# A change to a kernel

A Trainium2 kernel in Tile for eight cores. Each change is traced through the code before it is run; then its result is given, and at the end why.

## The inputs

From the reference program:

~~~python
D_MODEL = 1024
BATCH = 1
SEQ = 2048
DEPTH = 1
CHUNK = 64
Q_BLOCK = 128
A_HEADS = 4
A_DH = D_MODEL // 16
B_HEADS = 8
B_DH = D_MODEL // 16
IDX_HEADS = 16
IDX_DH = 64
TOPK_MAX = 256
D_FF = 4 * D_MODEL
EPS = 1e-6
D_MIX = A_HEADS * 2 * A_DH + B_HEADS * B_DH
IN_SIZES = (A_HEADS * 2 * A_DH, A_HEADS * 2 * A_DH, A_HEADS * 2 * A_DH,
            B_HEADS * B_DH, B_DH, B_DH,
            IDX_HEADS * IDX_DH, IDX_DH, IDX_HEADS)
N_IN = sum(IN_SIZES)
kernel_name = "hybrid_diffattn_dsa_adaln_block"
_drawn_inputs = setup_float32
def setup_float32(seed: int = 0) -> dict:
    key = jax.random.key(0)
    ks = jax.random.split(key, 16)
    nrm = jax.random.normal
    f32 = jnp.float32
    return {
        "x": nrm(ks[0], (BATCH, SEQ, D_MODEL), f32),
        "c": nrm(ks[1], (BATCH, D_MODEL), f32),
        "norm1_g": 1.0 + 0.02 * nrm(ks[2], (DEPTH, D_MODEL), f32),
        "norm2_g": 1.0 + 0.02 * nrm(ks[3], (DEPTH, D_MODEL), f32),
        "w_ada": nrm(ks[4], (DEPTH, D_MODEL, 6 * D_MODEL), f32) * D_MODEL ** -0.5,
        "b_ada": 0.02 * nrm(ks[5], (DEPTH, 6 * D_MODEL), f32),
        "w_in": nrm(ks[6], (DEPTH, D_MODEL, N_IN), f32) * D_MODEL ** -0.5,
        "lam_q1": 0.1 * nrm(ks[7], (DEPTH, A_DH), f32),
        "lam_k1": 0.1 * nrm(ks[8], (DEPTH, A_DH), f32),
        "lam_q2": 0.1 * nrm(ks[9], (DEPTH, A_DH), f32),
        "lam_k2": 0.1 * nrm(ks[10], (DEPTH, A_DH), f32),
        "subln_g": 1.0 + 0.02 * nrm(ks[11], (DEPTH, 2 * A_DH), f32),
        "w_out": nrm(ks[12], (DEPTH, D_MIX, D_MODEL), f32) * D_MIX ** -0.5,
        "w_ff1": nrm(ks[13], (DEPTH, D_MODEL, D_FF), f32) * D_MODEL ** -0.5,
        "w_ff2": nrm(ks[14], (DEPTH, D_FF, D_MODEL), f32) * D_FF ** -0.5,
        "final_g": 1.0 + 0.02 * nrm(ks[15], (D_MODEL,), f32),
    }
def setup_float32(seed=0):
    import zlib
    import numpy as np
    out = dict(_drawn_inputs(seed))
    spreads = {}
    factors = {'norm2_g': 10.555,
     'lam_q1': 37.576,
     'lam_k1': 59.432,
     'lam_q2': 33.307,
     'lam_k2': 53.107,
     'subln_g': 7.725,
     'final_g': 7.947}
    for name, (base, spread) in spreads.items():
        noise = np.random.default_rng([zlib.crc32(name.encode()), seed]).standard_normal(out[name].shape)
        drawn = base * np.exp(spread * noise) if base else spread * noise
        out[name] = __import__('jax').numpy.asarray(drawn.astype(out[name].dtype))
    for name, factor in factors.items():
        out[name] = (out[name] * factor).astype(out[name].dtype)
    return out
def setup_inputs():
    return {k: jnp.asarray(v).astype(jnp.bfloat16) for k, v in setup_float32(0).items()}
~~~

## The kernel

This version passes the check below. Parts that the changes do not touch are left out, as marked.

~~~python
import numpy as np
import ml_dtypes
from statistics import NormalDist
import concourse.bass as bass
from concourse import mybir
F32 = mybir.dt.float32
BF = mybir.dt.bfloat16
F16 = mybir.dt.float16
OP = mybir.AluOpType
AF = mybir.ActivationFunctionType
NEG = -1.0e17
BIGM = float(2 ** 40)
TOPK = 256
EPS = 1e-6
# ... lines 15 to 18 left out
def _tables():
# ... lines 20 to 24 left out
    cm = np.zeros((8, 128, 512), np.float32)
    nm = np.zeros((8, 128, 2, 512), np.float32)
    pt = np.zeros((8, 128, 16), np.float32)
# ... lines 28 to 55 left out
    sia = np.zeros((128, 4, 2, 64), np.float32)
    sib = np.zeros((128, 8, 64), np.float32)
# ... lines 58 to 68 left out
def kernel(tc, ins, outs):
    nc = tc.nc
    G8 = [list(range(8))]
    T = {k: nc.inline_tensor(v, name="ct_" + k) for k, v in _tables().items()}
    x, out = ins["x"], outs[0]
    w_in, w_out, w_ff1, w_ff2 = ins["w_in"], ins["w_out"], ins["w_ff1"], ins["w_ff2"]
    KB = 1024
    vg = nc.dram_tensor("vg", [8, 128, 2 * 581], BF)
    with tc.sbuf_pool(name="big", bufs=1) as big, tc.sbuf_pool(name="cst", bufs=1) as cst, \
            tc.sbuf_pool(name="rot", bufs=3) as rot, \
            tc.psum_pool(name="ps", bufs=1) as ps:
        R_A, R_B, R_C, R_D, R_E = 0, 64 * KB, 128 * KB, 144 * KB, 175 * KB
        def bt(shape, dt, off, name, bufs=1):
            return big.tile(shape, dt, name=name, tag=name, offset=off, bufs=bufs)
        def p3(shape, dt, name):
            return ps.tile(shape, dt, name=name, tag="s3", bufs=3, offset=0)
        def p2(shape, dt, name):
            return ps.tile(shape, dt, name=name, tag="s2", bufs=2, offset=0)
        def pmi(shape, dt, name):
            return ps.tile(shape, dt, name=name, tag="m", bufs=1, offset=14336)
        def pac(shape, dt, name):
            return ps.tile(shape, dt, name=name, tag="a", bufs=1, offset=12288)
        def pa3(name):
            return ps.tile([128, 3, 512], F32, name=name, tag="a3", bufs=1, offset=8192)
        def after(inst, dep):
            tc.add_manual_dep(inst.ins, dep.ins.name,
# ... lines 95 to 114 left out
        idb, ones = cb[:, 0:128], cb[:, 128:256]
        sia = cb[:, 256:768].rearrange("p (h i q) -> p h i q", h=4, i=2)
        sib = cb[:, 768:1280].rearrange("p (h q) -> p h q", h=8)
        idf, m8, i16 = cf[:, 0:128], cf[:, 128:136], cf[:, 136:152]
        pt = cst.tile([128, 16], F32, name="pt")
        e16 = cst.tile([16, 128], F16, name="e16")
        cm = cst.tile([128, 512], BF, name="cm")
# ... lines 122 to 129 left out
        rT = cst.tile([128, 31], F32, name="rT")
# ... lines 131 to 134 left out
        nc.vector.reciprocal(out=ce[:], in_=ce[:])
# ... lines 136 to 138 left out
        for cc in range(6):
# ... lines 140 to 145 left out
        def gather(dst, src, pat=None):
            with tc.collective(replica_groups=G8, shared_outs=[dst], sems=1) as cc:
                pat = pat or ("R p f -> S R p f" if dst.space == bass.MemoryType.DRAM else "R p f -> S p R f")
                inc = cc.remote_dma_broadcast_einops(dst, src, remote_sem=cc.sems[0], repeat=pat)
                cc.wait_inc(cc.sems[0], inc, acquire=[dst])
# ... lines 151 to 155 left out
        mh = cst.tile([128, 8], F32, name="mh")
# ... lines 157 to 161 left out
        onesf = cst.tile([128, 128], F32, name="onesf")
# ... lines 163 to 169 left out
        xT = bt([128, 8, 256], BF, R_D, "xT")
        for dq in range(2):
            px = p3([128, 4, 256], BF, "px")
            for d4 in range(4):
                for t in range(2):
                    dc = dq * 4 + d4
# ... lines 176 to 178 left out
        for dq in range(2):
# ... lines 180 to 182 left out
        sh1, g1m, sh2, g2m = mod[:, 0:8], mod[:, 16:24], mod[:, 24:32], mod[:, 40:48]
# ... lines 184 to 189 left out
        i_ = nc.sync.dma_start(out=pt[:], in_=T["pt"][bass.ds(pid, 1), :, :].rearrange("a p k -> (a p) k"))
        after(i_, iA1)
        i_ = nc.sync.dma_start(out=e16[:], in_=T["e16"][:])
        after(i_, iA1)
        nm = cst.tile([128, 2, 512], BF, name="nm")
        i_ = nc.sync.dma_start(out=nm[:], in_=T["nm"][bass.ds(pid, 1), :, :, :].rearrange("a p e k -> (a p) e k"))
        kg = bt([128, 9, 2048], F16, R_B, "kg")
        qa = bt([128, 16, 256], F16, R_B + 36864 + 18592, "qa")
        after(i_, iA1)
        hT = bt([128, 8, 256], F16, R_D + 4 * KB, "hT")
        for dc in range(8):
# ... lines 201 to 216 left out
        kscr2 = cst.tile([128, 1], F32, name="kscr2")
        iK0 = nc.gpsimd.tensor_copy(out=kscr[:], in_=kgi[:, 7, 255:256])
        for c0, c1 in ((AK, AK + 512), (BK, BK + 128), (AV, AV + 512), (AQ, AQ + 512), (BQ, BQ + 512)):
# ... lines 220 to 226 left out
        lv = cst.tile([128, 2, 64], F32, name="lv")
        lvb = cst.tile([128, 4, 64], BF, name="lvb")
# ... lines 229 to 232 left out
        for mq in range(4):
# ... lines 234 to 236 left out
            for hh in range(2):
                src = pq[hh * 64:hh * 64 + 64, :].rearrange("p (m j s q) -> p m j s q", m=2, j=4, s=2)
# ... lines 239 to 271 left out
        with tc.collective(replica_groups=G8, shared_outs=kdst, sems=2) as cc:
            incs = []
            for n, (m0, m1) in enumerate(((0, 4), (4, 9))):
                incs.append(cc.remote_dma_broadcast_einops(kdst[n], kloc[:, m0:m1, :].rearrange("p m (j i) -> p (m j) i", j=4),
                                                           remote_sem=cc.sems[n], repeat="R p a i -> S p a R i"))
# ... lines 277 to 279 left out
        sc = [bt([128, 1024], F32, R_C, "sc0"), bt([128, 2048], F32, R_C + 4096, "sc1")]
        s16 = [bt([128, 1024], F16, O_16, "s160"), bt([128, 2048], F16, O_16 + 2048, "s161")]
        cnt_e = [0]
        def index(t):
# ... lines 284 to 286 left out
            for g in range(2 * t + 2):
                acc = pac([128, 512], F32, "acc")
                jjs = [0, 1] if g <= 2 * t else [1]
                for u in range(4):
                    rels, evs = [], []
                    for jj in jjs:
                        j = 2 * t + jj
                        S = p3([128, 2, 512], F32, "S")
# ... lines 295 to 304 left out
                    first = True
                    for j, rel in rels:
                        for sf in range(2):
# ... lines 308 to 310 left out
                            i_ = nc.tensor.matmul(acc[ct * 32:ct * 32 + 32, :], lhsT=lw, rhs=rel[:, sf, :],
                                                  start=(u == 0), stop=(u == 3), tile_position=(0, ct * 32))
                            if first:
                                after(i_, evs[-1])
                                first = False
                dst = sc[t][:, g * 512:g * 512 + 512]
# ... lines 317 to 322 left out
                else:
                    dst = dst[64:128, :]
# ... lines 325 to 340 left out
        vt = bt([128, 16, 581], BF, R_B + 36864, "vt")
# ... lines 342 to 346 left out
        def st(name, n=2, dt=F32):
            return cst.tile([128, n], dt, name=name)
        junk = bt([128, 2048], F16, R_C + 12288, "junk")
        sel, okk = [], []
        def topk(t):
# ... lines 352 to 372 left out
            for rd in range(ROUNDS):
# ... lines 374 to 377 left out
                if rd > 0:
                    nc.vector.tensor_scalar(out=tmp[:], in0=c[:], scalar1=cp[:], scalar2=0.001, op0=OP.subtract, op1=OP.add)
                    nc.vector.reciprocal(out=tmp[:], in_=tmp[:])
# ... lines 381 to 384 left out
                nc.vector.tensor_tensor(out=tcur[:], in0=tcur[:], in1=step[:], op=OP.add)
            rk, bb, vv, m16, oh = k1("rk"), k1("bb"), k1("vv"), k1("m16", 16), k1("oh", 16)
            zt = bt([128, n], F32, R_A + 52480 + (6144 if t == 0 else 0), "zt%d" % t)
            sl = bt([128, n], BF, R_D + (16 + 2 * t) * KB, "sel%d" % t)
            sel.append(sl)
            nc.vector.tensor_scalar(out=junk[:, 0:n], in0=sc[t][:], scalar1=tcur[:], scalar2=0.0,
                                    op0=OP.is_le, op1=OP.add, accum_out=rk[:])
            nc.vector.tensor_tensor(out=bb[:], in0=tcur[:], in1=sig[:], op=OP.subtract)
            nc.vector.scalar_tensor_tensor(out=zt[:], in0=sc[t][:], scalar=bb[:], in1=junk[:, 0:n], op0=OP.subtract, op1=OP.mult)
            nc.vector.tensor_scalar(out=rk[:], in0=rk[:], scalar1=float(TOPK - n), scalar2=None, op0=OP.add)
# ... lines 395 to 397 left out
            nc.vector.scalar_tensor_tensor(out=oh[:], in0=i16, scalar=rk[:], in1=m16[:], op0=OP.is_equal, op1=OP.mult, accum_out=vv[:])
            okt = k1("okt")
            nc.vector.tensor_copy(out=okt[:], in_=vv[:])
            okk.append(okt)
            vv2, bb2 = k1("vv2"), k1("bb2")
            nc.vector.tensor_scalar(out=bb2[:], in0=bb[:], scalar1=pt[:, 6 + t:7 + t], scalar2=None, op0=OP.mult)
            nc.vector.tensor_scalar(out=vv2[:], in0=vv[:], scalar1=pt[:, 6 + t:7 + t], scalar2=pt[:, 8 + t:9 + t], op0=OP.mult, op1=OP.add)
            nc.vector.tensor_scalar(out=sl[:], in0=sc[t][:], scalar1=bb2[:], scalar2=vv2[:], op0=OP.subtract, op1=OP.is_ge)
        topk(0)
        index(1)
        for base, m0 in ((AQ, 0), (BQ, 8)):
            for mq in range(2):
                pq2 = pmi([128, 512], F32, "pq2")
                for mm in range(2):
                    projT(pq2[:, mm * 256:mm * 256 + 256], base + (2 * mq + mm) * 128, 128)
                v = pq2[:].rearrange("p (m q) -> p m q", m=2)
                dq_ = qa[0:64, m0 + 4 * mq:m0 + 4 * mq + 4, :].rearrange("p (m i) q -> p m i q", m=2)
                nc.scalar.mul(out=dq_[:, :, 0, :], in_=v[0:64], mul=0.125)
                nc.scalar.mul(out=dq_[:, :, 1, :], in_=v[64:128], mul=0.125)
# ... lines 417 to 635 stand in the diff
        rbc2 = pac([128, 256], F32, "rbc2")
        for t in range(2):
            nc.vector.tensor_scalar(out=dg2[:, t, :], in0=idf, scalar1=r2[:, t:t + 1], scalar2=None, op0=OP.mult)
            nc.tensor.matmul(rbc2[:, t * 128:t * 128 + 128], lhsT=onesf[:], rhs=dg2[:, t, :], start=True, stop=True)
        h2T = bt([128, 8, 256], BF, R_D + 20 * KB, "h2T")
        for dc in range(8):
            th = bt([128, 256], F32, R_D + 4 * KB, "th", 2)
            nc.vector.scalar_tensor_tensor(out=th[:], in0=x1T[:, dc, :], scalar=A2[:, dc:dc + 1], in1=rbc2[:], op0=OP.mult, op1=OP.mult)
            nc.scalar.activation(out=h2T[:, dc, :], in_=th[:], func=AF.Identity, bias=sh2[:, dc:dc + 1])
        uT = bt([128, 32, 256], BF, R_C, "uT")
        x1n = bt([128, 2, 1024], F32, R_E + 8 * KB, "x1n")
# ... lines 647 to 653 stand in the diff
                for dc in range(8):
                    nc.tensor.matmul(pu[:, k, :], lhsT=w1[fc // 8][:, dc, (fc % 8) * 128:(fc % 8) * 128 + 128], rhs=h2T[:, dc, :], start=(dc == 0), stop=(dc == 7))
            ru = bt([128, 4, 256], F32, R_E, "ru", 2)
            nc.scalar.activation(out=ru[:], in_=pu[:], func=AF.Relu)
            nc.vector.tensor_tensor(out=uT[:, f4 * 4:f4 * 4 + 4, :], in0=ru[:], in1=ru[:], op=OP.mult)
        for t in range(2):
            for d4 in range(2):
                pn = pmi([128, 4, 128], F32, "pn")
                for k in range(4):
                    nc.tensor.transpose(pn[:, k, :], x1T[:, d4 * 4 + k, t * 128:t * 128 + 128], idf)
                nc.scalar.copy(out=x1n[:, t, d4 * 512:d4 * 512 + 512], in_=pn[:].rearrange("p k q -> p (k q)"))
        for d4 in range(2):
            pg = pmi([128, 4, 128], F32, "pg")
            for k in range(4):
                dgg = rot.tile([128, 128], F32, name="dgg", tag="dgg", bufs=2)
                nc.vector.tensor_scalar(out=dgg[:], in0=idf, scalar1=g2m[:, d4 * 4 + k:d4 * 4 + k + 1], scalar2=None, op0=OP.mult)
                nc.tensor.matmul(pg[:, k, :], lhsT=onesf[:], rhs=dgg[:], start=True, stop=True)
            nc.scalar.copy(out=g2b[:, d4 * 512:d4 * 512 + 512], in_=pg[:].rearrange("p k q -> p (k q)"))
        og = bt([128, 8, 2, 1024], BF, R_A, "og")
        ov = out[0].rearrange("(j r i) d -> j i r d", r=8, i=64)
        fs, fr = st("fs", 4), st("fr")
# ... lines 675 to 683 stand in the diff
            for hf in range(2):
                hs = slice(hf * 512, hf * 512 + 512)
                nc.vector.tensor_tensor(out=yv[:, hs], in0=pf[:, hs], in1=g2b[:, hs], op=OP.mult)
                nc.vector.tensor_tensor(out=yv[:, hs], in0=yv[:, hs], in1=x1n[:, t, hs], op=OP.add)
                nc.scalar.activation(out=yq[:], in_=yv[:, hs], func=AF.Square, accum_out=fs[:, 2 * t + hf:2 * t + hf + 1])
            nc.vector.tensor_tensor(out=fr[:, t:t + 1], in0=fs[:, 2 * t:2 * t + 1], in1=fs[:, 2 * t + 1:2 * t + 2], op=OP.add)
            nc.vector.tensor_scalar(out=fr[:, t:t + 1], in0=fr[:, t:t + 1], scalar1=1.0 / 1024, scalar2=EPS, op0=OP.mult, op1=OP.add)
            nc.scalar.activation(out=fr[:, t:t + 1], in_=fr[:, t:t + 1], func=AF.Sqrt)
            nc.vector.reciprocal(out=fr[:, t:t + 1], in_=fr[:, t:t + 1])
            for hf in range(2):
                hs = slice(hf * 512, hf * 512 + 512)
                nc.vector.scalar_tensor_tensor(out=ob[:, hs], in0=yv[:, hs], scalar=fr[:, t:t + 1], in1=fgb[:, hs], op0=OP.mult, op1=OP.mult)
# ... lines 696 to 698 left out
~~~

## The check

Each version is built for the chip and then run in the instruction-level simulator with its race detector on. The run must end, and the outputs must be finite and agree with the reference within bounds. A version can fail by a data race, a semaphore race, a deadlock, NaN or inf, wrong values, a read of memory that it has not written, or a refusal by the build. The simulator fills memory that was never written with NaN and refuses most reads of bytes that still belong to an earlier tile. Tile gives a tile its slot at its first write; tiles of one tag take their slots in the order in which the code first writes them, while other ready work may be reordered; a deadlock over slots is found when the kernel is built. The race detector takes semaphore waits and drains, with what follows from them, as order. Queue order serves between TensorE's matmuls and transposes, except in the row-tile case below; on another engine it does not order a compute instruction's write after an earlier compute instruction's read, whatever the distance. It also counts as data races, when nothing orders them, two engines on one PSUM bank and 32-partition quadrant, reads included; two matmuls from different row tiles of one tiling mode into one bank and quadrant; and two Pool instructions in which different Q7 cores both read or both write the same 16 partitions, the cores being counted from each operand's start partition. A wait on an engine's compute instruction covers its earlier compute instructions. Most reads of SBUF or PSUM bytes last written under another tensor's name are refused, padding included.

## Change 1, to the kernel above

~~~diff
--- before.py
+++ after.py
@@ -417,219 +417,365 @@
         tc.no_sync_barrier()
         topk(1)
         for n in range(2):
-            nc.vector.tensor_tensor(out=lv[:, n, :], in0=lvb[:, 2 * n, :], in1=lvb[:, 2 * n + 1, :], op=OP.mult)
+            nc.gpsimd.tensor_tensor(out=lv[:, n, :], in0=lvb[:, 2 * n, :], in1=lvb[:, 2 * n + 1, :], op=OP.mult)
         lam = st("lam")
-        nc.vector.reduce_sum(out=lam[:], in_=lv[:, 0:2, :], axis=mybir.AxisListType.X)
+        for n in range(2):
+            nc.scalar.activation(out=lv[:, n, :], in_=lv[:, n, :], func=AF.Copy, accum_out=lam[:, n:n + 1])
         nc.scalar.activation(out=lam[:], in_=lam[:], func=AF.Exp)
         nlam = st("nlam", 1)
-        nc.vector.scalar_tensor_tensor(out=nlam[:], in0=lam[:, 0:1], scalar=-1.0, in1=lam[:, 1:2], op0=OP.mult, op1=OP.add)
-        nc.vector.tensor_scalar(out=nlam[:], in0=nlam[:], scalar1=-0.2, scalar2=None, op0=OP.add)
-        lsc, lis, le2 = st("lsc", 1), st("lis", 1), st("le2", 1)
-        nc.vector.tensor_scalar(out=lsc[:], in0=nlam[:], scalar1=-1.0, scalar2=1.0, op0=OP.mult, op1=OP.max)
-        nc.vector.tensor_tensor(out=lsc[:], in0=lsc[:], in1=nlam[:], op=OP.max)
-        nc.vector.reciprocal(out=lis[:], in_=lsc[:])
-        nc.vector.tensor_tensor(out=nlam[:], in0=nlam[:], in1=lis[:], op=OP.mult)
-        nc.vector.tensor_scalar(out=le2[:], in0=lis[:], scalar1=lis[:], scalar2=EPS, op0=OP.mult, op1=OP.mult)
-        nc.vector.tensor_scalar(out=le2[:], in0=le2[:], scalar1=1e-30, scalar2=None, op0=OP.max)
+        lsc, lis, le2, g8 = st("lsc", 1), st("lis", 1), st("le2", 1), st("g8", 1)
+        mone, ph8 = st("mone", 8), st("ph8", 8)
+        nc.gpsimd.memset(mone[:], -1.0)
+        nc.gpsimd.memset(ph8[:], 0.5)
+        nc.gpsimd.tensor_tensor(out=nlam[:], in0=lam[:, 1:2], in1=lam[:, 0:1], op=OP.subtract)
+        nc.gpsimd.tensor_scalar(out=nlam[:], in0=nlam[:], scalar1=-0.2, scalar2=None, op0=OP.add)
+        nc.gpsimd.tensor_scalar(out=lsc[:], in0=nlam[:], scalar1=-1.0, scalar2=1.0, op0=OP.mult, op1=OP.max)
+        nc.gpsimd.tensor_tensor(out=lsc[:], in0=lsc[:], in1=nlam[:], op=OP.max)
+        nc.gpsimd.tensor_tensor(out=lis[:], in0=lsc[:], in1=mone[:, 0:1], op=OP.pow)
+        nc.gpsimd.tensor_tensor(out=nlam[:], in0=nlam[:], in1=lis[:], op=OP.mult)
+        nc.gpsimd.tensor_scalar(out=le2[:], in0=lis[:], scalar1=lis[:], scalar2=EPS, op0=OP.mult, op1=OP.mult)
+        nc.gpsimd.tensor_scalar(out=le2[:], in0=le2[:], scalar1=1e-30, scalar2=None, op0=OP.max)
+        nc.gpsimd.tensor_scalar(out=g8[:], in0=rT[:, 30:31], scalar1=0.8, scalar2=None, op0=OP.mult)
         def kap(b, m):
             return kg[:, m, b * 128:b * 128 + 128]
         def cmap(b):
             return cm[:, (b % 4) * 128:(b % 4) * 128 + 128]
         UNITS = [[0], [1], [2], [3], [4], [5], [6], [7], [8, 9], [10, 11], [12, 13, 14, 15]]
-        oA = bt([128, 2, 4, 128], F32, R_D + 23 * KB, "oA")
-        ssq = st("ssq", 8)
-        sq2 = bt([128, 128], F32, R_E + 6784, "sq2")
-        mone = st("mone", 8)
-        nc.gpsimd.memset(mone[:], -1.0)
-        for hp in range(2):
-            a3 = pa3("accA")
-            accs = [a3[:, k, :] for k in range(3)]
-            def areg(n, lo=0):
-                return accs[n // 3][lo:128, (n % 3) * 129:(n % 3) * 129 + 129]
-            for un in UNITS:
-                j0 = un[0] // 4
-                nq = 256 - 64 * j0
-                S = p2([128, 2, 512], F32, "S")
-                per = len(un) * 4 * nq // 2
-                started = [False, False]
-                for bi, b in enumerate(un):
+        mixT = bt([128, 8, 256], BF, R_D + 4 * KB, "mixT")
+        ssq, srt, lall = st("ssq", 8), st("srt", 8), st("lall", 32)
+        last = [None]
+        def inorder(i_):
+            if last[0] is not None:
+                tc.add_manual_dep(i_.ins, last[0].ins.name,
+                                  mybir.DependencyInfo(mybir.DependencyClass.NoSync, mybir.DependencyReason.SCHED_ONLY), reason="order")
+        def maxA(S, e, c0, m, j0, fb):
+            return nc.tensor.matmul(S[:, e, c0:c0 + 256 - 64 * j0], lhsT=fb[0][0:16, m:m + 1].to_broadcast([16, 128]), rhs=fb[1][:, 64 * j0:256],
+                                    start=False, stop=False, skip_group_check=True)
+        def qkA(hp, un, fb=None):
+            j0 = un[0] // 4
+            nq = 256 - 64 * j0
+            S = p2([128, 2, 512], F32, "S")
+            per = len(un) * 4 * nq // 2
+            started = [False, False]
+            for bi, b in enumerate(un):
+                for hh in range(2):
+                    for i in range(2):
+                        f = (bi * 4 + hh * 2 + i) * nq
+                        e, c0 = f // per, f % per
+                        m = 4 * hp + 2 * hh + i
+                        i_ = nc.tensor.matmul(S[:, e, c0:c0 + nq], lhsT=kap(b, m), rhs=qa[:, m, 64 * j0:256],
+                                              start=not started[e], stop=False, skip_group_check=True)
+                        started[e] = True
+                        if fb:
+                            maxA(S, e, c0, m, j0, fb)
+                f = bi * 4 * nq
+                if 4 * nq <= per:
+                    e, c0 = f // per, f % per
+                    i_ = nc.tensor.matmul(S[:, e, c0:c0 + 4 * nq].rearrange("p (m q) -> p m q", m=4)[:, :, 0:64], lhsT=cmap(b),
+                                          rhs=sia[:, 2 * hp:2 * hp + 2, :, :].rearrange("p h i q -> p (h i) q"),
+                                          start=False, stop=True, skip_group_check=True)
+                else:
+                    for e in range(2):
+                        i_ = nc.tensor.matmul(S[:, e, 0:per].rearrange("p (i q) -> p i q", i=2)[:, :, 0:64], lhsT=cmap(b),
+                                              rhs=sia[:, 2 * hp + e, :, :], start=False, stop=True, skip_group_check=True)
+            last[0] = i_
+            P = bt([128, 1024], BF, R_E + 8 * KB, "P" + ("f" if fb else ""), 4)
+            nc.scalar.activation(out=P[:, 0:2 * per].rearrange("p (e q) -> p e q", e=2), in_=S[:, :, 0:per], func=AF.Exp)
+            return P
+        def pvA(hp, un, P, accs):
+            j0 = un[0] // 4
+            nq = 256 - 64 * j0
+            first = True
+            for bi, b in enumerate(un):
+                for t in range(2):
+                    q0, q1 = max(64 * j0, 128 * t), 128 * t + 128
+                    if q1 <= q0:
+                        continue
                     for hh in range(2):
                         for i in range(2):
-                            f = (bi * 4 + hh * 2 + i) * nq
-                            e, c0 = f // per, f % per
-                            nc.tensor.matmul(S[:, e, c0:c0 + nq], lhsT=kap(b, 4 * hp + 2 * hh + i), rhs=qa[:, 4 * hp + 2 * hh + i, 64 * j0:256],
-                                             start=not started[e], stop=False, skip_group_check=True)
-                            started[e] = True
-                    f = bi * 4 * nq
-                    if 4 * nq <= per:
-                        e, c0 = f // per, f % per
-                        nc.tensor.matmul(S[:, e, c0:c0 + 4 * nq].rearrange("p (m q) -> p m q", m=4)[:, :, 0:64], lhsT=cmap(b),
-                                         rhs=sia[:, 2 * hp:2 * hp + 2, :, :].rearrange("p h i q -> p (h i) q"),
-                                         start=False, stop=True, skip_group_check=True)
-                    else:
-                        for e in range(2):
-                            nc.tensor.matmul(S[:, e, 0:per].rearrange("p (i q) -> p i q", i=2)[:, :, 0:64], lhsT=cmap(b),
-                                             rhs=sia[:, 2 * hp + e, :, :], start=False, stop=True, skip_group_check=True)
-                P = bt([128, 1024], BF, R_E + 8 * KB, "P", 4)
-                nc.scalar.activation(out=P[:, 0:2 * per].rearrange("p (e q) -> p e q", e=2), in_=S[:, :, 0:per], func=AF.Exp)
-                for bi, b in enumerate(un):
-                  for t in range(2):
-                    for hh in range(2):
-                        h = 2 * hp + hh
-                        for i in range(2):
                             f = (bi * 4 + hh * 2 + i) * nq - 64 * j0
-                            if True:
-                                q0, q1 = max(64 * j0, 128 * t), 128 * t + 128
-                                if q1 <= q0:
-                                    continue
-                                n = (hh * 2 + i) * 2 + t
-                                nc.tensor.matmul(areg(n, q0 - 128 * t), lhsT=P[:, f + q0:f + q1], rhs=vt[:, b, h * 129:h * 129 + 129],
-                                                 start=(b == 0 and n in (0, 4, 6)), stop=(b == 8 * t + 7), skip_group_check=True)
-            acs = bt([128, 3, 387], F32, R_E, "acs")
+                            n = (hh * 2 + i) * 2 + t
+                            i_ = nc.tensor.matmul(accs[:, n // 3, (n % 3) * 129:(n % 3) * 129 + 129][q0 - 128 * t:128, :],
+                                                  lhsT=P[:, f + q0:f + q1], rhs=vt[:, b, (2 * hp + hh) * 129:(2 * hp + hh) * 129 + 129],
+                                                  start=(b == 0 and n in (0, 4, 6)), stop=(b == 8 * t + 7), skip_group_check=True)
+                            if first:
+                                inorder(i_)
+                                first = False
+        def evA(hp, a3, oA, sfx=""):
+            acs = bt([128, 3, 387], F32, R_E, "acs" + sfx)
             nc.scalar.copy(out=acs[:, 0:2, :], in_=a3[:, 0:2, 0:387])
             nc.scalar.copy(out=acs[:, 2, 0:258], in_=a3[:, 2, 0:258])
-            rl = rot.tile([128, 3, 3], F32, name="rl", tag="rl", bufs=2)
+            rl = rot.tile([128, 8], F32, name="rl", tag="rl", bufs=2)
             av = acs[:].rearrange("p e (k v) -> p e k v", v=129)
-            nc.gpsimd.tensor_tensor(out=rl[:, 0:2, :].unsqueeze(3), in0=av[:, 0:2, :, 128:129], in1=mone[:, 0:6].rearrange("p (e k o) -> p e k o", e=2, o=1), op=OP.pow)
-            nc.gpsimd.tensor_tensor(out=rl[:, 2, 0:2].unsqueeze(2), in0=av[:, 2, 0:2, 128:129], in1=mone[:, 0:2].unsqueeze(2), op=OP.pow)
+            ve = nc.vector if hp else nc.gpsimd
+            la = lall[:, hp * 8:hp * 8 + 8]
+            ve.tensor_scalar(out=la[:, 0:6].rearrange("p (e k o) -> p e k o", e=2, o=1), in0=av[:, 0:2, :, 128:129], scalar1=1e-36, scalar2=None, op0=OP.max)
+            ve.tensor_scalar(out=la[:, 6:8].unsqueeze(2), in0=av[:, 2, 0:2, 128:129], scalar1=1e-36, scalar2=None, op0=OP.max)
+            if hp:
+                ve.reciprocal(out=rl[:], in_=la)
+            else:
+                ve.tensor_tensor(out=rl[:], in0=la, in1=mone[:], op=OP.pow)
             for hh in range(2):
                 for t in range(2):
                     tms = []
                     for i in range(2):
                         n = hh * 4 + 2 * i + t
-                        tm = bt([128, 128], F32, R_E + 4736, "tm", 4)
+                        tm = bt([128, 128], F32, R_E + 4736, "tm" + sfx, 4)
                         c0 = (n % 3) * 129
-                        ve = nc.vector if hp else nc.gpsimd
-                        ve.tensor_scalar(out=tm[:], in0=acs[:, n // 3, c0:c0 + 128], scalar1=rl[:, n // 3, n % 3:n % 3 + 1],
-                                                scalar2=(nlam if i else lis)[:], op0=OP.mult, op1=OP.mult)
+                        ve.tensor_scalar(out=tm[:], in0=acs[:, n // 3, c0:c0 + 128], scalar1=rl[:, n:n + 1],
+                                         scalar2=(nlam if i else lis)[:], op0=OP.mult, op1=OP.mult)
                         tms.append(tm)
-                    od = oA[:, t, 2 * hp + hh, :]
-                    ve.tensor_tensor(out=od, in0=tms[0][:], in1=tms[1][:], op=OP.add)
-        for n in range(8):
-            od = oA[:, n // 4, n % 4, :]
-            nc.vector.scalar_tensor_tensor(out=sq2[:], in0=od, scalar=1.0, in1=od, op0=OP.mult, op1=OP.mult, accum_out=ssq[:, n:n + 1])
-        srt = st("srt", 8)
-        ph8 = st("ph8", 8)
-        nc.gpsimd.memset(ph8[:], 0.5)
-        nc.gpsimd.tensor_tensor(out=srt[:], in0=ssq[:], in1=ph8[:], op=OP.pow)
-        nc.gpsimd.tensor_scalar(out=ssq[:], in0=ssq[:], scalar1=1.0 / 128, scalar2=le2[:], op0=OP.mult, op1=OP.add)
-        nc.gpsimd.tensor_tensor(out=ssq[:], in0=ssq[:], in1=mh[:], op=OP.pow)
-        nc.gpsimd.tensor_scalar(out=srt[:], in0=srt[:], scalar1=lsc[:], scalar2=1.8446743e19, op0=OP.mult, op1=OP.is_le)
-        nc.gpsimd.tensor_tensor(out=ssq[:], in0=ssq[:], in1=srt[:], op=OP.mult)
-        mixT = bt([128, 8, 256], BF, R_D + 4 * KB, "mixT")
-        g8 = st("g8", 1)
-        nc.vector.tensor_scalar(out=g8[:], in0=rT[:, 30:31], scalar1=0.8, scalar2=None, op0=OP.mult)
-        onA = bt([128, 2, 4, 128], BF, R_D + 27 * KB, "onA")
-        for t in range(2):
-            for h in range(4):
-                nc.gpsimd.tensor_scalar(out=onA[:, t, h, :], in0=oA[:, t, h, :], scalar1=ssq[:, t * 4 + h:t * 4 + h + 1], scalar2=None, op0=OP.mult)
-        selT = bt([128, 16, 256], BF, R_D + 8 * KB, "selT")
-        for t in range(2):
-            for b4 in range(2 * t + 2):
-                ps4 = pmi([128, 4, 128], BF, "ps4")
-                for a in range(4):
-                    b = b4 * 4 + a
-                    nc.tensor.transpose(ps4[:, a, :], sel[t][:, b * 128:b * 128 + 128], idb)
-                nc.vector.tensor_copy(out=selT[:, b4 * 4:b4 * 4 + 4, t * 128:t * 128 + 128], in_=ps4[:])
-        a3 = pa3("accB")
-        accs = [a3[:, k, :] for k in range(3)]
-        def breg(n, lo=0):
-            return accs[n // 7][lo:128, (n % 7) * 65:(n % 7) * 65 + 65]
-        def pvB(b):
+                    ve.tensor_tensor(out=oA[:, t, 2 * hp + hh, :], in0=tms[0][:], in1=tms[1][:], op=OP.add)
+        def normA(oA, sfx=""):
+            sq2 = bt([128, 128], F32, R_E + 6784, "sq2" + sfx)
+            for n in range(8):
+                od = oA[:, n // 4, n % 4, :]
+                nc.vector.scalar_tensor_tensor(out=sq2[:], in0=od, scalar=1.0, in1=od, op0=OP.mult, op1=OP.mult, accum_out=ssq[:, n:n + 1])
+            nc.gpsimd.tensor_tensor(out=srt[:], in0=ssq[:], in1=ph8[:], op=OP.pow)
+            nc.gpsimd.tensor_scalar(out=ssq[:], in0=ssq[:], scalar1=1.0 / 128, scalar2=le2[:], op0=OP.mult, op1=OP.add)
+            nc.gpsimd.tensor_tensor(out=ssq[:], in0=ssq[:], in1=mh[:], op=OP.pow)
+            nc.gpsimd.tensor_scalar(out=srt[:], in0=srt[:], scalar1=lsc[:], scalar2=1.8446743e19, op0=OP.mult, op1=OP.is_le)
+            nc.gpsimd.tensor_tensor(out=ssq[:], in0=ssq[:], in1=srt[:], op=OP.mult)
+            onA = bt([128, 2, 4, 128], BF, R_D + 27 * KB, "onA" + sfx)
+            for t in range(2):
+                for h in range(4):
+                    nc.gpsimd.tensor_scalar(out=onA[:, t, h, :], in0=oA[:, t, h, :], scalar1=ssq[:, t * 4 + h:t * 4 + h + 1], scalar2=None, op0=OP.mult)
+            return onA
+        def mixA(onA):
+            for t in range(2):
+                pt4 = pmi([128, 4, 128], BF, "pt4")
+                for h in range(4):
+                    nc.tensor.transpose(pt4[:, h, :], onA[:, t, h, :], idb)
+                nc.scalar.activation(out=mixT[:, 0:4, t * 128:t * 128 + 128], in_=pt4[:], func=AF.Copy, scale=g8[:])
+        def transpose_sel(sels, selT):
+            for t in range(2):
+                for b4 in range(2 * t + 2):
+                    ps4 = pmi([128, 4, 128], BF, "ps4")
+                    for a in range(4):
+                        b = b4 * 4 + a
+                        nc.tensor.transpose(ps4[:, a, :], sels[t][:, b * 128:b * 128 + 128], idb)
+                    nc.vector.tensor_copy(out=selT[:, b4 * 4:b4 * 4 + 4, t * 128:t * 128 + 128], in_=ps4[:])
+        UB = [(b, u) for b in range(8) for u in range(2)] + [(b, 0) for b in range(8, 12)] + [(12, 0), (14, 0)]
+        def qkB(b, u, dst, fb=None):
             j0 = b // 4
             nq = 256 - 64 * j0
-            pv_ = PB[b].rearrange("p (h q) -> p h q", h=8)
-            nc.vector.tensor_tensor(out=pv_, in0=pv_, in1=selT[:, b, 64 * j0:256].unsqueeze(1).to_broadcast([128, 8, nq]), op=OP.mult)
-            for t in range(2):
-                for h in range(8):
-                    q0, q1 = max(64 * j0, 128 * t), 128 * t + 128
-                    if q1 <= q0:
-                        continue
-                    n = t * 8 + h
-                    nc.tensor.matmul(breg(n, q0 - 128 * t), lhsT=pv_[:, h, q0 - 64 * j0:q1 - 64 * j0], rhs=vt[:, b, 516:581],
-                                     start=(b == 0 and n in (0, 7, 14)), stop=(b == 8 * t + 7), skip_group_check=True)
-        PB = []
-        off = R_A
-        for b in range(16):
+            hb = {0: 2, 1: 2, 2: 4, 3: 8}[j0]
+            S = p2([128, 2, 512], F32, "S")
+            for e in range(2):
+                bk_ = b + e if j0 == 3 else b
+                h0 = 0 if j0 == 3 else (u * 2 + e) * hb
+                nc.tensor.matmul(S[:, e, 0:hb * nq], lhsT=kap(bk_, 8), rhs=qa[:, 8 + h0:8 + h0 + hb, 64 * j0:256],
+                                 start=True, stop=False, skip_group_check=True)
+                if fb:
+                    for h in range(hb):
+                        maxA(S, e, h * nq, 8 + h0 + h, j0, fb)
+                i_ = nc.tensor.matmul(S[:, e, 0:hb * nq].rearrange("p (i q) -> p i q", i=hb)[:, :, 0:64],
+                                      lhsT=cmap(bk_), rhs=sib[:, h0:h0 + hb, :], start=False, stop=True, skip_group_check=True)
+            last[0] = i_
+            nc.scalar.activation(out=dst.rearrange("p (e q) -> p e q", e=2), in_=S[:, :, 0:hb * nq], func=AF.Exp)
+        def pvB(b, pv2d, selT, accs):
             j0 = b // 4
             nq = 256 - 64 * j0
-            if b < 12 or b % 2 == 0:
-                w_ = 8 * nq * (2 if b >= 12 else 1)
-                pbt = bt([128, w_], BF, off, "PB%d" % b)
-                off += 2 * w_
-            PB.append(pbt[:, (b % 2) * 512:(b % 2) * 512 + 512] if b >= 12 else pbt[:])
-            if b >= 12 and b % 2 == 0:
-                continue
-            for un in ([[b - 1, b]] if b >= 12 else [[b]]):
-                nu = 1 if b >= 8 else 2
-                hb = {0: 2, 1: 2, 2: 4, 3: 8}[j0]
-                for u in range(nu):
-                    S = p2([128, 2, 512], F32, "S")
-                    for e in range(2):
-                        bk_ = un[e] if j0 == 3 else b
-                        h0 = 0 if j0 == 3 else (u * 2 + e) * hb
-                        nc.tensor.matmul(S[:, e, 0:hb * nq], lhsT=kap(bk_, 8), rhs=qa[:, 8 + h0:8 + h0 + hb, 64 * j0:256],
-                                         start=True, stop=False, skip_group_check=True)
-                        nc.tensor.matmul(S[:, e, 0:hb * nq].rearrange("p (i q) -> p i q", i=hb)[:, :, 0:64],
-                                         lhsT=cmap(bk_), rhs=sib[:, h0:h0 + hb, :], start=False, stop=True, skip_group_check=True)
-                    n_ = 2 * hb * nq
-                    nc.scalar.activation(out=pbt[:, u * n_:u * n_ + n_].rearrange("p (e q) -> p e q", e=2), in_=S[:, :, 0:hb * nq], func=AF.Exp)
-            for b_ in ([b - 1, b] if b >= 12 else [b]):
-                pvB(b_)
-        wo = bt([128, 8, 1024], BF, R_C, "wo")
-        nc.sync.dma_start(out=wo[:], in_=w_out[0].rearrange("(a p) e -> p a e", p=128))
+            pv_ = pv2d.rearrange("p (h q) -> p h q", h=8)
+            nc.vector.tensor_tensor(out=pv_, in0=pv_, in1=selT[:, b, 64 * j0:256].unsqueeze(1).to_broadcast([128, 8, nq]), op=OP.mult)
+            first = True
+            for t in range(2):
+                q0, q1 = max(64 * j0, 128 * t), 128 * t + 128
+                if q1 <= q0:
+                    continue
+                for h in range(8):
+                    n = t * 8 + h
+                    i_ = nc.tensor.matmul(accs[:, n // 7, (n % 7) * 65:(n % 7) * 65 + 65][q0 - 128 * t:128, :],
+                                          lhsT=pv_[:, h, q0 - 64 * j0:q1 - 64 * j0], rhs=vt[:, b, 516:581],
+                                          start=(b == 0 and n in (0, 7, 14)), stop=(b == 8 * t + 7), skip_group_check=True)
+                    if first:
+                        inorder(i_)
+                        first = False
+        def evB(accs, sfx=""):
+            rB = rot.tile([128, 16], F32, name="rB", tag="rB", bufs=1)
+            oB = bt([128, 16, 64], BF, R_D + 29 * KB, "oB" + sfx)
+            for k in range(3):
+                nn = 7 if k < 2 else 2
+                v = accs[:, k, 0:nn * 65].rearrange("p (n v) -> p n v", v=65)
+                la = lall[:, 16 + k * 7:16 + k * 7 + nn]
+                nc.vector.tensor_scalar(out=la.unsqueeze(2), in0=v[:, :, 64:65], scalar1=1e-36, scalar2=None, op0=OP.max)
+                nc.vector.reciprocal(out=rB[:, k * 7:k * 7 + nn], in_=la)
+                nc.vector.tensor_tensor(out=oB[:, k * 7:k * 7 + nn, :], in0=v[:, :, 0:64],
+                                        in1=rB[:, k * 7:k * 7 + nn].unsqueeze(2).to_broadcast([128, nn, 64]), op=OP.mult)
+            for t in range(2):
+                pt4 = pmi([128, 4, 128], BF, "pt4")
+                for cch in range(4):
+                    nc.tensor.transpose(pt4[:, cch, :], oB[:, t * 8 + 2 * cch:t * 8 + 2 * cch + 2, :].rearrange("p n v -> p (n v)"), idb)
+                nc.vector.tensor_copy(out=mixT[:, 4:8, t * 128:t * 128 + 128], in_=pt4[:])
+        PB, boff = {}, R_A
+        for b in list(range(12)) + [12, 14]:
+            w_ = 8 * (256 - 64 * (b // 4)) * (2 if b >= 12 else 1)
+            PB[b] = (w_, boff)
+            boff += 2 * w_
+        pend, nstep = [], [0]
+        def advance():
+            nstep[0] += 1
+            while pend and pend[0][0] <= nstep[0]:
+                pend.pop(0)[1]()
+        accA, oA = [None, None], bt([128, 2, 4, 128], F32, R_D + 23 * KB, "oA")
+        for hp in range(2):
+            for un in UNITS:
+                P = qkA(hp, un)
+                advance()
+                def goA(hp=hp, un=un, P=P):
+                    if un[0] == 0:
+                        accA[hp] = pa3("accA")
+                    pvA(hp, un, P, accA[hp])
+                    if un[0] == 12:
+                        evA(hp, accA[hp], oA)
+                pend.append((nstep[0] + 1, goA))
+        accB, onA, pbt, selT = [None], [None], {}, [None]
+        for n, (b, u) in enumerate(UB):
+            if u == 0:
+                pbt[b] = bt([128, PB[b][0]], BF, PB[b][1], "PB%d" % b)
+            nu = 2 if b < 8 else 1
+            w_ = PB[b][0] // nu
+            qkB(b, u, pbt[b][:, u * w_:u * w_ + w_])
+            advance()
+            if n == 1:
+                onA[0] = normA(oA)
+                selT[0] = bt([128, 16, 256], BF, R_D + 8 * KB, "selT")
+                transpose_sel(sel, selT[0])
+            def goB(b=b):
+                if b == 0:
+                    accB[0] = pa3("accB")
+                for b_ in ([b, b + 1] if b >= 12 else [b]):
+                    o_ = (b_ - b) * 512
+                    pvB(b_, pbt[b][:, o_:o_ + 512] if b >= 12 else pbt[b][:], selT[0], accB[0])
+            if u == nu - 1:
+                pend.append((nstep[0] + 2, goB))
+        while pend:
+            pend.pop(0)[1]()
         w1 = {}
         def w1load(fq):
             w1[fq] = bt([128, 8, 1024], BF, R_A + fq * 16 * KB, "w1%d" % fq)
             nc.sync.dma_start(out=w1[fq][:], in_=w_ff1[0, :, fq * 1024:fq * 1024 + 1024].rearrange("(a p) e -> p a e", p=128))
-        w1load(3)
-        for fq in range(3):
+        wo = bt([128, 8, 1024], BF, R_A + 48 * KB, "wo")
+        nc.sync.dma_start(out=wo[:], in_=w_out[0].rearrange("(a p) e -> p a e", p=128))
+        for fq in (1, 2):
             w1load(fq)
+        mixA(onA[0])
+        evB(accB[0])
+        tc.no_sync_barrier()
+        x1T = bt([128, 8, 256], F32, R_D + 8 * KB, "x1T")
+        r2 = st("r2")
+        def outproj(sfx=""):
+            sqT = bt([128, 8, 256], BF, R_D + 16 * KB, "sqT" + sfx)
+            psn = pmi([128, 2], F32, "psn")
+            for dq in range(4):
+                py = ps.tile([128, 2, 256], F32, name="py", tag="b1", bufs=4, offset=0)
+                for d2 in range(2):
+                    dc = dq * 2 + d2
+                    for mc in range(8):
+                        nc.tensor.matmul(py[:, d2, :], lhsT=wo[:, mc, dc * 128:dc * 128 + 128], rhs=mixT[:, mc, :], start=(mc == 0), stop=(mc == 7))
+                for d2 in range(2):
+                    dc = dq * 2 + d2
+                    nc.vector.scalar_tensor_tensor(out=x1T[:, dc, :], in0=py[:, d2, :], scalar=g1m[:, dc:dc + 1], in1=xT[:, dc, :], op0=OP.mult, op1=OP.add)
+                nc.scalar.activation(out=sqT[:, dq * 2:dq * 2 + 2, :], in_=x1T[:, dq * 2:dq * 2 + 2, :], func=AF.Square)
+                for d2 in range(2):
+                    dc = dq * 2 + d2
+                    for t in range(2):
+                        nc.tensor.matmul(psn[:, t:t + 1], lhsT=sqT[:, dc, t * 128:t * 128 + 128], rhs=ones[:, 0:1],
+                                         start=(dc == 0 and t == 0), stop=(dc == 7), skip_group_check=True)
+            nc.vector.tensor_scalar(out=r2[:], in0=psn[:], scalar1=1.0 / 1024, scalar2=EPS, op0=OP.mult, op1=OP.add)
+        nc.scalar.activation(out=kscr2[:], in_=mh[:, 0:1], func=AF.Square)
+        nc.scalar.activation(out=kscr2[:], in_=kscr2[:], func=AF.Sqrt)
+        gd, gs, gi = st("gd", 32), st("gs", 1), st("gi", 1, mybir.dt.int32)
+        nc.vector.tensor_scalar(out=gd[:], in0=lall[:], scalar1=1e-30, scalar2=None, op0=OP.is_ge)
+        nc.vector.scalar_tensor_tensor(out=gd[:], in0=lall[:], scalar=1e30, in1=gd[:], op0=OP.is_le, op1=OP.mult, accum_out=gs[:])
         for t in range(2):
-            pt4 = pmi([128, 4, 128], BF, "pt4")
-            for h in range(4):
-                nc.tensor.transpose(pt4[:, h, :], onA[:, t, h, :], idb)
-            nc.scalar.activation(out=mixT[:, 0:4, t * 128:t * 128 + 128], in_=pt4[:], func=AF.Copy, scale=g8[:])
-        rB = st("rB", 21)
-        oB = bt([128, 16, 64], BF, R_D + 29 * KB, "oB")
-        for k in range(3):
-            nn = 7 if k < 2 else 2
-            v = accs[k][:, 0:nn * 65].rearrange("p (n v) -> p n v", v=65)
-            nc.vector.reciprocal(out=rB[:, k * 7:k * 7 + nn].unsqueeze(2), in_=v[:, :, 64:65])
-            nc.vector.tensor_tensor(out=oB[:, k * 7:k * 7 + nn, :], in0=v[:, :, 0:64],
-                                    in1=rB[:, k * 7:k * 7 + nn].unsqueeze(2).to_broadcast([128, nn, 64]), op=OP.mult)
-        for t in range(2):
-            pt4 = pmi([128, 4, 128], BF, "pt4")
-            for cch in range(4):
-                nc.tensor.transpose(pt4[:, cch, :], oB[:, t * 8 + 2 * cch:t * 8 + 2 * cch + 2, :].rearrange("p n v -> p (n v)"), idb)
-            nc.vector.tensor_copy(out=mixT[:, 4:8, t * 128:t * 128 + 128], in_=pt4[:])
-        tc.no_sync_barrier()
+            bd = st("bd%d" % t, 1)
+            nc.vector.tensor_scalar(out=bd[:], in0=okk[t][:], scalar1=0.0, scalar2=pt[:, 6 + t:7 + t], op0=OP.is_le, op1=OP.mult)
+            nc.vector.tensor_tensor(out=gs[:], in0=gs[:], in1=bd[:], op=OP.subtract)
+        pfl = pac([128, 2], F32, "pfl")
+        nc.tensor.matmul(pfl[:, 0:1], lhsT=onesf[:], rhs=gs[:], start=True, stop=True)
+        nc.vector.tensor_scalar(out=gi[:], in0=pfl[:, 0:1], scalar1=4095.5, scalar2=None, op0=OP.is_ge)
+        outproj()
+        flag = nc.values_load(gi[0:1, 0:1], min_val=0, max_val=1)
+        with tc.If(flag < 1):
+            fsel = [bt([128, 1024], BF, R_A, "fsel0"), bt([128, 2048], BF, R_A + 2 * KB, "fsel1")]
+            fselT = bt([128, 16, 256], BF, R_A + 6 * KB, "fselT")
+            fj = bt([128, 2048], F32, R_E, "fj")
+            fjb = bt([128, 2048], BF, R_C + 12 * KB, "fjb")
+            lo, hi, mid, ge, df = [rot.tile([128, 1], F32, name="f" + k, tag="f" + k, bufs=1) for k in ("lo", "hi", "mid", "ge", "df")]
+            for t in range(2):
+                n = 1024 * (t + 1)
+                nc.vector.scalar_tensor_tensor(out=fj[:, 0:n], in0=sc[t][:], scalar=NEG * 0.1, in1=sc[t][:], op0=OP.is_ge, op1=OP.mult)
+                nc.vector.tensor_reduce(out=hi[:], in_=fj[:, 0:n], axis=mybir.AxisListType.X, op=OP.max)
+                nc.vector.tensor_reduce(out=lo[:], in_=fj[:, 0:n], axis=mybir.AxisListType.X, op=OP.min)
+                nc.vector.tensor_scalar(out=hi[:], in0=hi[:], scalar1=1e-6, scalar2=None, op0=OP.add)
+                for _ in range(44):
+                    nc.vector.tensor_tensor(out=mid[:], in0=lo[:], in1=hi[:], op=OP.add)
+                    nc.vector.tensor_scalar(out=mid[:], in0=mid[:], scalar1=0.5, scalar2=None, op0=OP.mult)
+                    nc.vector.tensor_scalar(out=fjb[:, 0:n], in0=sc[t][:], scalar1=mid[:], scalar2=0.0, op0=OP.is_ge, op1=OP.add, accum_out=ge[:])
+                    nc.vector.tensor_scalar(out=ge[:], in0=ge[:], scalar1=TOPK - 0.5, scalar2=None, op0=OP.is_ge)
+                    nc.vector.tensor_tensor(out=df[:], in0=mid[:], in1=lo[:], op=OP.subtract)
+                    nc.vector.scalar_tensor_tensor(out=lo[:], in0=df[:], scalar=ge[:], in1=lo[:], op0=OP.mult, op1=OP.add)
+                    nc.vector.tensor_tensor(out=df[:], in0=hi[:], in1=mid[:], op=OP.subtract)
+                    nc.vector.scalar_tensor_tensor(out=hi[:], in0=df[:], scalar=ge[:], in1=mid[:], op0=OP.mult, op1=OP.add)
+                nc.vector.tensor_scalar(out=lo[:], in0=lo[:], scalar1=pt[:, 6 + t:7 + t], scalar2=pt[:, 8 + t:9 + t], op0=OP.mult, op1=OP.add)
+                nc.vector.tensor_scalar(out=fsel[t][:], in0=sc[t][:], scalar1=lo[:], scalar2=None, op0=OP.is_ge)
+            transpose_sel(fsel, fselT)
+            ngm = bt([16, 256], F32, R_A + 14 * KB, "ngm")
+            mx, mg = [rot.tile([128, 16], F32, name=k, tag=k, bufs=1) for k in ("fmx", "fmg")]
+            for t in range(2):
+                nc.vector.memset(mx[:], -1e30)
+                nc.vector.memset(mg[:], -1e30)
+                for m in range(16):
+                    for g in range(2 * t + 2):
+                        lo_ = 0 if g <= 2 * t else 64
+                        S = p2([128, 512], F32, "Sx")
+                        nc.tensor.matmul(S[:], lhsT=qa[:, m, t * 128:t * 128 + 128], rhs=kg[:, min(m, 8), g * 512:g * 512 + 512],
+                                         start=True, stop=(g < 2 * t), skip_group_check=True)
+                        if g >= 2 * t:
+                            sl = sia[:, m // 2, 0, :] if m < 8 else sib[:, m - 8, :]
+                            nc.tensor.matmul(S[lo_:lo_ + 64, :], lhsT=sl, rhs=cm[:], start=False, stop=True, skip_group_check=True)
+                        src = S
+                        if m >= 8:
+                            fx = bt([128, 512], F32, R_E, "fx")
+                            nc.vector.tensor_scalar(out=fx[:], in0=fsel[t][:, g * 512:g * 512 + 512], scalar1=-1.0, scalar2=BIGM, op0=OP.add, op1=OP.mult)
+                            nc.vector.tensor_tensor(out=fx[:], in0=fx[:], in1=S[:], op=OP.add)
+                            src = fx
+                        nc.vector.tensor_reduce(out=mg[lo_:128, m:m + 1], in_=src[lo_:128, :], axis=mybir.AxisListType.X, op=OP.max)
+                        nc.vector.tensor_tensor(out=mx[lo_:128, m:m + 1], in0=mx[lo_:128, m:m + 1], in1=mg[lo_:128, m:m + 1], op=OP.max)
+                pmx = pmi([128, 128], F32, "pmx")
+                nc.tensor.transpose(pmx[0:16, :], mx[:], idf)
+                nc.vector.tensor_scalar(out=ngm[:, t * 128:t * 128 + 128], in0=pmx[0:16, :], scalar1=-1.0, scalar2=None, op0=OP.mult)
+            fb = (idf, ngm)
+            foA = bt([128, 2, 4, 128], F32, R_D + 23 * KB, "oAf")
+            for hp in range(2):
+                a3 = pa3("accA")
+                for un in UNITS:
+                    pvA(hp, un, qkA(hp, un, fb), a3)
+                evA(hp, a3, foA, "f")
+            fonA = normA(foA, "f")
+            a3 = pa3("accB")
+            for n, (b, u) in enumerate(UB):
+                nu = 2 if b < 8 else 1
+                w_ = PB[b][0] // nu
+                if u == 0:
+                    fp = bt([128, 2048], BF, R_E + 8 * KB, "fp", 2)
+                qkB(b, u, fp[:, u * w_:u * w_ + w_], fb)
+                if u == nu - 1:
+                    for b_ in ([b, b + 1] if b >= 12 else [b]):
+                        o_ = (b_ - b) * 512
+                        pvB(b_, fp[:, o_:o_ + 512] if b >= 12 else fp[:, 0:PB[b][0]], fselT, a3)
+            mixA(fonA)
+            evB(a3, "f")
+            outproj("f")
+        last[0] = None
+        for fq in (0, 3):
+            w1load(fq)
         w2 = []
         for fq in range(4):
             w2.append(bt([128, 8, 1024], BF, R_B + fq * 16 * KB, "w2%d" % fq))
+        for fq in (1, 2, 0, 3):
             nc.sync.dma_start(out=w2[fq][:], in_=w_ff2[0, fq * 1024:fq * 1024 + 1024, :].rearrange("(a p) e -> p a e", p=128))
-        x1T = bt([128, 8, 256], F32, R_D + 8 * KB, "x1T")
-        sqT = bt([128, 8, 256], BF, R_D + 16 * KB, "sqT")
-        nc.scalar.activation(out=kscr2[:], in_=mh[:, 0:1], func=AF.Square)
-        nc.scalar.activation(out=kscr2[:], in_=kscr2[:], func=AF.Sqrt)
-        psn = pmi([128, 2], F32, "psn")
-        for dq in range(4):
-            py = ps.tile([128, 2, 256], F32, name="py", tag="b1", bufs=4, offset=0)
-            for d2 in range(2):
-                dc = dq * 2 + d2
-                for mc in range(8):
-                    nc.tensor.matmul(py[:, d2, :], lhsT=wo[:, mc, dc * 128:dc * 128 + 128], rhs=mixT[:, mc, :], start=(mc == 0), stop=(mc == 7))
-            for d2 in range(2):
-                dc = dq * 2 + d2
-                nc.vector.scalar_tensor_tensor(out=x1T[:, dc, :], in0=py[:, d2, :], scalar=g1m[:, dc:dc + 1], in1=xT[:, dc, :], op0=OP.mult, op1=OP.add)
-            nc.scalar.activation(out=sqT[:, dq * 2:dq * 2 + 2, :], in_=x1T[:, dq * 2:dq * 2 + 2, :], func=AF.Square)
-            for d2 in range(2):
-                dc = dq * 2 + d2
-                for t in range(2):
-                    nc.tensor.matmul(psn[:, t:t + 1], lhsT=sqT[:, dc, t * 128:t * 128 + 128], rhs=ones[:, 0:1],
-                                     start=(dc == 0 and t == 0), stop=(dc == 7), skip_group_check=True)
-        r2 = st("r2")
-        nc.vector.tensor_scalar(out=r2[:], in0=psn[:], scalar1=1.0 / 1024, scalar2=EPS, op0=OP.mult, op1=OP.add)
         nc.scalar.activation(out=r2[:], in_=r2[:], func=AF.Sqrt)
         nc.vector.reciprocal(out=r2[:], in_=r2[:])
         dg2 = bt([128, 2, 128], F32, R_D + 6 * KB, "dg2")
@@ -647,7 +793,7 @@
         g2b = bt([128, 1024], F32, R_D + 24 * KB, "g2b")
         fgb = bt([128, 1024], BF, R_D + 28 * KB, "fgb")
         nc.scalar.dma_start(out=fgb[:], in_=ins["final_g"][:].partition_broadcast(128))
-        for f4 in (6, 7, 0, 1, 2, 3, 4, 5):
+        for f4 in (2, 3, 4, 5, 0, 1, 6, 7):
             pu = p3([128, 4, 256], F32, "pu")
             for k in range(4):
                 fc = f4 * 4 + k
@@ -675,9 +821,9 @@
         for t in range(2):
             pf = p3([128, 1024], F32, "pf")
             for hf in range(2):
-                for fc in [24, 25, 26, 27, 28, 29, 30, 31] + list(range(24)):
+                for fc in list(range(8, 24)) + list(range(8)) + list(range(24, 32)):
                     nc.tensor.matmul(pf[:, hf * 512:hf * 512 + 512], lhsT=uT[:, fc, t * 128:t * 128 + 128], rhs=w2[fc // 8][:, fc % 8, hf * 512:hf * 512 + 512],
-                                     start=(fc == 24), stop=(fc == 23))
+                                     start=(fc == 8), stop=(fc == 31))
             yv = bt([128, 1024], F32, R_A + 32 * KB, "yv", 2)
             yq = bt([128, 512], F32, R_A + 40 * KB, "yq", 2)
             ob = bt([128, 1024], BF, R_A + 48 * KB, "ob", 2)
~~~

### Trace

1. The hunks, in order.
 - Lambda block: the product of `lvb` moves to gpsimd, the sum to `nc.scalar.activation(... func=AF.Copy, accum_out=lam[:, n:n + 1])`, and the chain `nlam, lsc, lis, le2, g8` to gpsimd.
 - Attention A becomes `qkA`/`pvA`/`evA`/`normA`/`mixA`, with PV one step late through `pend`. Tags s2, a3, P; new `lall` [128,32].
 - Attention B becomes `qkB`/`pvB`/`evB`, with PV two steps late. PB lies at R_A.
 - `wo` moves from R_C to R_A+48K; w1 1 and 2 load early, 0 and 3 later.
 - `outproj` is made a function; a flag is computed from `lall` and `okk`; a `tc.If(flag < 1)` holds an exact fallback using R_A, R_C+12K, R_E, R_D.
 - w2 loads, the `f4` loop and the `fc` loop are reordered.

2. Lambda. The old form was lam0·(-1)+lam1; the new is `in0=lam[:, 1:2], in1=lam[:, 0:1], op=OP.subtract`, the same value. `mone` is memset before `lis = lsc^-1`, and `lsc` is at least 1. `lvb`, `lv` and `lam` are SBUF tiles, so gpsimd may touch them; the Trainium skill's PSUM page bars it only from PSUM. All operands start at partition 0, so each Q7 core keeps its own 16 partitions. `g8` reads `rT`, which the old code read too. Values hold.

3. `qkA` shapes. Unit [0]: j0=0, nq=256, per=512; f=0,256 go to e=0 and f=512,768 to e=1, each bank starting once through `started[e]`. Since 4·256 > 512, the else arm writes the mask on both banks. Unit [4]: nq=192, per=384, c0=0,192. Unit [8,9]: nq=128, per=512, b=8 in e=0, b=9 in e=1. Unit [12..15]: nq=64, two blocks per bank. The exp reads `S[:, :, 0:per]`, all of it written.

4. `pvA` flags. The loop order is t, hh, i with n=(hh·2+i)·2+t, so for b=0 the sequence is 0,2,4,6,1,3,5,7. The first in bank 0 (n 0–2) is 0, in bank 1 (3–5) is 4, in bank 2 (6,7) is 6; these are exactly the `start` values. At b=4 to 7, q0=64 gives output partitions 64:128 for t=0; at b=8, t=0 is skipped because q1<=q0. For t=1 the partial write comes at b=12. The accumulation bits stay set on the touched quadrants. Correct.

5. Could the delay deadlock the slots? PV of unit n is held behind QK of unit n+1 by `inorder`. That QK needs an S slot (2), freed by exp n-1, which needs a P slot (4), freed by PV n-5. No cycle. The hp=0 last PV and `evA` run at the first `advance()` of hp=1, and hp=1's `accA` is first written one step later, after the copies that release hp=0's. The final hp=1 unit runs at B's n=0 advance; `normA` runs at n=1, so `oA` is complete when read.

6. `evA` indices. `la[:, 0:6]` is n=e·3+k, `la[:, 6:8]` is n=6,7; `rl[:, n:n + 1]` matches `acs[:, n // 3, c0:c0 + 128]`. `acs[:, 2, 258:387]` stays unwritten, but the reads take `av[:, 2, 0:2, ...]` and columns below 258. On hp=0 gpsimd reads `acs` in SBUF, filled by ScalarE. Closed.

7. B. UB yields (b,0),(b,1) for b 0–7, then 8–11, 12, 14. b=0: w_=1024 = 2·512. b=4: 768 = 2·384. b=8: 4 heads·128·2 = 1024. b=12: `bk_ = b + e`, 8 heads·64·2 = 1024, and `goB` takes 512 at (b_-b)·512. PB bytes: 16384+12288+8192+4096 = 40960, below `wo` at 49152. `goB` of b=0 is due two steps after n=1, and `selT` is written at n=1, so it exists. Starts 0,7,14 fit seven 65-column groups per bank.

8. `lall` coverage: A writes 0:8 and 8:16; B writes 16:23, 23:30 and 30:32. All 32 columns are filled before `gd` reads them. `rB` needs 7+7+2=16, its exact width.

9. Does keeping `sc` alive collide? It occupies R_C..R_C+12288. `wo`, formerly at R_C, is now at R_A+48K, where `zt` (52480 up) is dead after `topk(1)`; the old w1 3 load took the same place at this stage. `uT` takes R_C after the If. `fjb` takes R_C+12K for 4 KiB, `junk`'s old bytes. `x1T` at R_D+8K covers `selT` and `sqT` at 16K covers `sel`, both finished, and the fallback uses `fselT` in R_A instead. Tile carries the releases.

10. Fallback regions: `fsel0` 2 KiB, `fsel1` 4, `fselT` 8, `ngm` 1, ending at R_A+15K, below w1 1 at R_A+16K. w1 0 and w1 3 load after the If, when `fsel` and `wo` are done. `kg`, `qa`, `vt` in R_B survive until w2. `fj` is 8 KiB at R_E; `Pf` and `fp` are 8 KiB each from R_E+8K, reaching the same end as `x1n`.

11. Flag. A good partition sums 32, so 128·32=4096 ≥ 4095.5 and one failure gives at most 4095. `onesf` is used as an all-ones broadcast matrix. `bd` subtracts when `okk` is not positive on rows that select. `pfl` takes bank 6, shared with `accB`, whose VectorE readers finish in `evB`; slot release orders it. Would the inputs trip it? Every row sees at least its own chunk of 64 keys, and w_in is unit-variance scaled, so sums should lie far within 1e-30 to 1e30. The branch is probably skipped, though it is still built. `gi` is int32 written from a 0/1 compare.

12. If taken or merely built, is the fallback legal? `Sx` adds the mask on 64 rows at partition 0 or 64, and every VectorE instruction has at most one PSUM tensor. `maxA` broadcasts a [16,1] fp32 column as weights against `ngm` [16,·], both starting at partition 0. This puts -max on head m across all keys, since lhsT is one only in row m. `inorder` always has an inside instruction as its source, as `qkA`/`qkB` set `last[0]` first, and `last[0] = None` follows the If. Whether `DependencyReason.SCHED_ONLY` and `values_load` are accepted rests on the builder; `tc.If(rv < n)` itself is the documented form.

13. PSUM in `outproj`: `psn` in bank 7, `py` four slots in banks 0–3, each slot one bank. The first matmul of each `d2` half starts with its own flag, and the first half is complete before the second clears bits, so no partial sum is lost. `r2` is written before the If, perhaps again inside, then Sqrt follows.

14. Tail. `f4` order 2,3,4,5,0,1,6,7 consumes w1 1,2,0,3. `fc` order 8–23, 0–7, 24–31 covers 32 values with `start=(fc == 8)` and `stop=(fc == 31)`, first and last. SBUF growth is a few hundred bytes of small tiles.

15. Weighing. No index, flag or lifetime fault appears. The riskiest new access is the conditional rewriting of `mixT`, `x1T` and `r2` while early weight loads are in flight; it is closed by `for fq in (0, 3): w1load(fq)` standing after the If and by `fselT` ending below w1 1. What remains is builder acceptance of the branch. The forecast is a pass.

Verdict before the run: it passes the check (chance of passing: 75 in 100).

### Result

The version was refused by the build.

~~~text
AssertionError: tensor_tensor on nc.gpsimd: max with in0 dt.float32, in1 dt.float32 and out dt.float32 has no Pool-engine datapath: with a floating-point out the Pool engine runs only pow, or add, subtract and mult on floating-point inputs (neuron-cc: NCC_IBIR766 "the Pool engine only supports pow/add/subtract/mult for float TensorTensor", or NCC_IXCG966 / NCC_IXCG083 when in0 is a 32- or 64-bit integer); use nc.vector.tensor_tensor
~~~

## Trying a fix

The message refuses a `tensor_tensor` on `nc.gpsimd` with op max and float32 for in0, in1 and out: with a floating-point output that form runs only pow, add, subtract and mult on Pool. The change moved the lambda chain from VectorE to `nc.gpsimd`. One of its lines is `nc.gpsimd.tensor_tensor(out=lsc[:], in0=lsc[:], in1=nlam[:], op=OP.max)`, and `lsc` and `nlam` are F32 through `st`. Step 2 of the trace checked memory and partitions, not the operation. Every other printed gpsimd `tensor_tensor` is mult, subtract, add or pow; the other maxima on Pool are `tensor_scalar`, and the one before this line was built without complaint. The repair must supply max(-nlam, 1, nlam), for instance on an engine that has the form. `nc.vector`, which the message names, does; only this line returns there.

~~~diff
--- before.py
+++ after.py
@@ -431,5 +431,5 @@
         nc.gpsimd.tensor_scalar(out=nlam[:], in0=nlam[:], scalar1=-0.2, scalar2=None, op0=OP.add)
         nc.gpsimd.tensor_scalar(out=lsc[:], in0=nlam[:], scalar1=-1.0, scalar2=1.0, op0=OP.mult, op1=OP.max)
-        nc.gpsimd.tensor_tensor(out=lsc[:], in0=lsc[:], in1=nlam[:], op=OP.max)
+        nc.vector.tensor_tensor(out=lsc[:], in0=lsc[:], in1=nlam[:], op=OP.max)
         nc.gpsimd.tensor_tensor(out=lis[:], in0=lsc[:], in1=mone[:, 0:1], op=OP.pow)
         nc.gpsimd.tensor_tensor(out=nlam[:], in0=nlam[:], in1=lis[:], op=OP.mult)
~~~

VectorE takes a float32 max of two [128,1] SBUF tiles, as this line did before the change, so the refusal goes and the value stays the same. Tile adds the waits from Pool to VectorE and back; all earlier producers of `lsc` and `nlam` precede it, so no cycle arises. No space is added. The main risk is a second fault hidden behind the early build stop, most likely in the large conditional fallback, its placed tiles or its broadcast weights. Chance of passing: 66 in 100.

The patched version passed the check.

The run confirms that the Pool maximum was the fault, and that no second one showed in the build or in the simulated run; the patched version was not run on a chip. The patch cures the fault for the check. It gives up one instruction of the move to Pool and adds a handover to VectorE and back. A Pool `tensor_scalar` with `scalar1=nlam[:]` was another candidate, in the form that `le2` uses with `lis`.

## Why change 1 failed

What decides the case is the operation, not the operands' place: a Pool `tensor_tensor` with a floating-point output has a short list of operations, and a maximum is not on it. The rule comes from the build's message. Before the change the same line stood on `nc.vector`, and that engine protected it. The build stopped there, so nothing after it had been tested until the patched version ran.

On a chip. The build refuses this version, so no program exists and nothing reaches a chip.

The trace in hindsight. Step 2 went wrong. It checked values, memory, start partitions and core ownership of the gpsimd chain and ended "Values hold", but never set the `op=` of each moved `tensor_tensor` against what Pool accepts. A sign was printed: the printed lines of the earlier kernel used `tensor_tensor` on gpsimd only with pow, mult and add (the add through `ve` when `hp` is 0), and its maximum of two tensors ran on `nc.vector`. That was a reason to doubt the line; the rule itself had to be known from the builder.

Step 11 says that one failure gives "at most 4095". That holds for a failing `lall` entry. For a failing `okk` row, `bd` subtracts a value taken from `pt`, whose table is left out, so there the bound rests on that value.

Steps 12 and 15 sought the remaining build risk in the branch, which the patched version keeps and which the build accepted.

To carry over. When a change moves floating-point `tensor_tensor` instructions from VectorE to gpsimd, check each one's `op` against add, subtract, mult and pow; a maximum of two tensors is refused there, and leaving that one line on `nc.vector` passed here.
